# A change to a kernel

A Trainium2 kernel in Tile for eight cores. Each change is traced through the code before it is run; then its result is given, and at the end why.

## The inputs

From the reference program:

~~~python
D_MODEL = 1024
BATCH = 1
SEQ = 2048
DEPTH = 1
N_MEM = 256
MIX_WIDTH = D_MODEL
CONV_WIDTH = MIX_WIDTH // 2
CONV_GROUPS = 8
CONV_K = 3
GLA_HEADS = 4
GLA_DV = (MIX_WIDTH - CONV_WIDTH) // GLA_HEADS
GLA_DK = GLA_DV // 2
GLA_K_TOTAL = GLA_HEADS * GLA_DK
GLA_V_TOTAL = GLA_HEADS * GLA_DV
GLA_LOWRANK = 16
GLA_GATE_NORM = 16.0
GLA_CHUNK = 64
XA_HEADS = 4
XA_HEAD_DIM = D_MODEL // XA_HEADS
D_FF = 4 * D_MODEL
EPS = 1e-6
SPLITS = [CONV_WIDTH, CONV_WIDTH, CONV_WIDTH,
          GLA_K_TOTAL, GLA_K_TOTAL, GLA_V_TOTAL, GLA_V_TOTAL,
          GLA_LOWRANK, GLA_LOWRANK]
W_IN_COLS = int(sum(SPLITS))
kernel_name = "hybrid_conv_gla_memxattn_encoder_block"
_drawn_inputs = setup_float32
def setup_float32(seed: int = 0) -> dict:
    key = jax.random.key(0)
    ks = jax.random.split(key, 24)
    L, D = DEPTH, D_MODEL
    nrm = lambda k, shape, fan_in: jax.random.normal(k, shape, jnp.float32) * (fan_in ** -0.5)
    gain = lambda k, shape: 1.0 + 0.01 * jax.random.normal(k, shape, jnp.float32)
    bias = lambda k, shape: 0.1 * jax.random.normal(k, shape, jnp.float32)
    return {
        "x": jax.random.normal(ks[0], (BATCH, SEQ, D), jnp.float32),
        "mem": jax.random.normal(ks[1], (BATCH, N_MEM, D), jnp.float32),
        "mix_norm": gain(ks[2], (L, D)),
        "w_in": nrm(ks[3], (L, D, W_IN_COLS), D),
        "conv_w": nrm(ks[4], (L, CONV_K, CONV_WIDTH), CONV_K),
        "conv_norm": gain(ks[5], (L, CONV_WIDTH)),
        "w_af": nrm(ks[6], (L, GLA_LOWRANK, GLA_K_TOTAL), GLA_LOWRANK),
        "b_af": bias(ks[7], (L, GLA_K_TOTAL)),
        "w_ab": nrm(ks[8], (L, GLA_LOWRANK, GLA_K_TOTAL), GLA_LOWRANK),
        "b_ab": bias(ks[9], (L, GLA_K_TOTAL)),
        "gla_norm": gain(ks[10], (L, GLA_DV)),
        "w_out": nrm(ks[11], (L, MIX_WIDTH, D), MIX_WIDTH),
        "xa_norm": gain(ks[12], (L, D)),
        "mem_norm": gain(ks[13], (L, D)),
        "w_xq": nrm(ks[14], (L, D, D), D),
        "w_xkv": nrm(ks[15], (L, D, 2 * D), D),
        "w_xo": nrm(ks[16], (L, D, D), D),
        "mlp_norm": gain(ks[17], (L, D)),
        "w_up": nrm(ks[18], (L, D, D_FF), D),
        "w_down": nrm(ks[19], (L, D_FF, D), D_FF),
        "final_norm": gain(ks[20], (D,)),
    }
def setup_float32(seed=0):
    import zlib
    import numpy as np
    out = dict(_drawn_inputs(seed))
    spreads = {}
    factors = {'mix_norm': 4.293,
     'conv_norm': 8.0,
     'b_af': 5.133,
     'b_ab': 4.993,
     'gla_norm': 8.0,
     'xa_norm': 8.0,
     'mem_norm': 8.0,
     'mlp_norm': 7.247,
     'final_norm': 5.925}
    for name, (base, spread) in spreads.items():
        noise = np.random.default_rng([zlib.crc32(name.encode()), seed]).standard_normal(out[name].shape)
        drawn = base * np.exp(spread * noise) if base else spread * noise
        out[name] = __import__('jax').numpy.asarray(drawn.astype(out[name].dtype))
    for name, factor in factors.items():
        out[name] = (out[name] * factor).astype(out[name].dtype)
    return out
def setup_inputs():
    return {k: jnp.asarray(v).astype(jnp.bfloat16) for k, v in setup_float32(0).items()}
~~~

## The kernel

This version passes the check below. Parts that the changes do not touch are left out, as marked.

~~~python
import numpy as np
import concourse.bass as bass
import concourse.tile as tile
from concourse import mybir
from concourse.libnrt import PhysicalAddress, get_dma_mask_from_physical, logical_to_physical_core_id
BF = mybir.dt.bfloat16
F32 = mybir.dt.float32
FH = mybir.dt.float16
AF = mybir.ActivationFunctionType
OP = mybir.AluOpType
AX = mybir.AxisListType
ET = mybir.EngineType
EPS = 1e-6
# ... lines 14 to 20 stand in the diff
    nc = tc.nc
    V, S, G, PE = nc.vector, nc.scalar, nc.gpsimd, nc.tensor
    out = outs[0] if isinstance(outs, (list, tuple)) else outs
    pid = nc.partition_id()
    import ml_dtypes
    bf = ml_dtypes.bfloat16
    sidx = np.arange(128)[:, None]
    cidx = np.arange(128)[None, :]
    u16 = lambda a: np.ascontiguousarray(a).view(np.uint16)
    cst_np = np.concatenate([
        u16(np.eye(128, dtype=np.float16)), u16(np.eye(128, dtype=bf)), u16(np.ones((128, 128), dtype=bf)),
        u16(np.kron(np.eye(2), np.ones((64, 64))).astype(bf)),
        (sidx <= cidx).astype(np.uint16),
# ... lines 34 to 58 stand in the diff
        es.enter_context(tc.manual_schedule(engines={ET.PE, ET.Activation, ET.DVE, ET.Pool, ET.SP}))
# ... lines 60 to 66 stand in the diff
        ident, ones, blk1 = (ck[:, i * 128:i * 128 + 128].bitcast(BF) for i in (1, 2, 3))
        maskt = ck[:, 512:640]
# ... lines 69 to 76 stand in the diff
        def rows(ap1d):
            return ap1d.rearrange("(k p) -> k p", p=128)
        S.dma_start(out=prow[0:8, :], in_=rows(ins["mix_norm"][0]))
        wab = cst.tile([33, 512], BF, name="wab")
        V.memset(wab[:], 0.0)
        epst = cst.tile([128, 1], F32, name="epst")
        V.memset(epst[:], EPS)
        lnst = cst.tile([128, 1], F32, name="lnst")
        V.memset(lnst[:], -float(np.log(16.0)))
        S.dma_start(out=wab[0:16, 0:256], in_=ins["w_af"][0])
        S.dma_start(out=wab[16:32, 256:512], in_=ins["w_ab"][0])
        S.preload_act_table_set("natural_log_exp_and_others")
# ... lines 89 to 95 stand in the diff
                src = src.rearrange("j d -> (j d)")
# ... lines 97 to 104 stand in the diff
            t = wp.tile([128, n], BF, tag="w", name="w_" + key)
            v = t[:].rearrange("p (k n) -> p k n", k=k1 - k0)
            eng.dma_start(out=v, in_=W[key][:, k0:k1, c0:c1])
            return v
        wlr = cst.tile([128, 8, 32], BF, name="wlr")
        nc.sync.dma_start(out=wlr[:], in_=W["w_in"][:, :, 3072:3104])
        w_qk = wchunk("w_in", 0, 8, 1536, 2048)
        memt = big.tile([128, 2, 1024], BF, tag="k4", bufs=8, name="memt")
# ... lines 113 to 131 stand in the diff
        def warm_up(n):
            for i in range(n):
                PE.matmul(pw[:], lhsT=warm[:, 0:128], rhs=warm[:], start=True, stop=True)
        warm_up(9)
        gf = cst.tile([128, 64], F32, name="gf")
        g_mix, g_mem, g_conv, g_gla = gf[:, 0:8], gf[:, 12:20], gf[:, 32:36], gf[:, 36:37]
        g_xa, g_mlp = gf[:, 37:45], gf[:, 45:53]
        def sumsq(xap, n, width, on_act):
            junk = wk.tile([128, 1024], BF, tag="w2k", name="junk", bufs=6)
            ss = wk.tile([128, 1], F32, tag="ss", name="ss", bufs=4)
            if on_act:
                S.activation(junk[:n, :width], xap, AF.Square, accum_out=ss[:n])
            else:
                V.scalar_tensor_tensor(junk[:n, :width], xap, 1.0, xap, OP.mult, OP.mult, accum_out=ss[:n])
            return ss
        def rstd(ss, n, width):
            S.activation(ss[:n], ss[:n], AF.Ln, scale=1.0 / width, bias=epst[:n])
            S.activation(ss[:n], ss[:n], AF.Exp, scale=-0.5)
        def trans_T(xs):
            pa_, pb_ = psum([128, 5, 128], FH), psum([128, 3, 128], FH)
            for k in range(8):
                PE.transpose(pa_[:, k, :] if k < 5 else pb_[:, k - 5, :], xs[:, k * 128:k * 128 + 128], idh)
            return pa_, pb_
        def evac_T(p, dst, g):
            V.tensor_tensor(dst[:, 0:5, :], p[0][:], bcast(g[:, 0:5], 128), OP.mult)
            for k in range(5, 8):
                S.activation(dst[:, k, :], p[1][:, k - 5, :], AF.Copy, scale=g[:, k:k + 1])
        hT = big.tile([128, 8, 258], FH, tag="k4", bufs=8, name="hT")
        ss0 = sumsq(xt[:, 0, :], 128, 1024, True)
        ss1 = sumsq(xt[:, 1, :], 128, 1024, False)
        p_g = psum([128, 8], BF)
        PE.transpose(p_g[:], prow[:], ident[0:8, 0:8])
        V.tensor_copy(gf[:, 0:8], p_g[:])
        warm_up(5)
        rstd(ss0, 128, 1024)
        rstd(ss1, 128, 1024)
        xs_, px = [], []
        for b, ss in ((0, ss0), (1, ss1)):
            xs = wk.tile([128, 1024], FH, tag="w2k", name="xs", bufs=6)
            V.tensor_scalar(xs[:], xt[:, b, :], ss[:], None, OP.mult)
            px.append(trans_T(xs))
# ... lines 173 to 178 stand in the diff
        own = lambda k: hT[:, k, 1:257]
        full = lambda k: hT[:, k, :]
        plr = psum([32, 256])
        proj(plr[:], wlr, 0, 32, own)
        lr = big.tile([33, 256], BF, name="lr")
        V.memset(lr[32:33, :], 1.0)
        S.copy(lr[0:32, :], plr[:])
        pk = psum([128, 2, 256])
        proj(pk[:, 0, :], w_qk, 256, 128, own)
        s16 = 1.0 / 16.0
# ... lines 189 to 198 stand in the diff
        S.activation(la[:, 0, :], pz[0][:], AF.Abs)
        V.tensor_scalar(mn[:, 0, :], pz[0][:], 0.0, None, OP.min)
        S.activation(la[:, 1, :], pz[1][:], AF.Abs)
        S.activation(la[:, 0, :], la[:, 0, :], AF.Exp, scale=-1.0)
        S.activation(la[:, 1, :], la[:, 1, :], AF.Exp, scale=-1.0)
        mss[0] = sumsq(memt[:, 0, :], 128, 1024, False)
        S.activation(la[:, 0, :], la[:, 0, :], AF.Ln, bias=1.0)
        S.activation(la[:, 1, :], la[:, 1, :], AF.Ln, bias=1.0)
        for b in range(2):
            V.tensor_tensor(lah[:, b, :], mn[:, b, :], la[:, b, :], OP.subtract)
        mss[1] = sumsq(memt[:, 1, :], 128, 1024, False)
        kT = big.tile([128, 2, 256], FH, name="kT")
        qT = big.tile([128, 2, 256], FH, name="qT")
        S.copy(kT[:], pk[:])
        pq = psum([128, 2, 256])
        for t in range(2):
            proj(pq[:, t, :], w_qk, t * 128, 128, own)
        vt = big.tile([128, 2, 512], FH, name="vt")
        pv_ = [psum([128, 512]) for b in range(2)]
        def vproj(b, k0, k1):
            for k in range(k0, k1):
                PE.matmul(pv_[b][:], lhsT=hT[:, k, 1 + b * 128:129 + b * 128], rhs=w_v[:, k, :], start=(k == 0), stop=(k == 7))
        vproj(0, 0, 4)
        ppc = [psum([128, 4, 128]) for dd in range(2)]
        phs = psum([128, 8, 2])
        for dd in range(2):
            for t in range(2):
                for b in range(2):
                    fs = slice(dd * 256 + t * 128, dd * 256 + t * 128 + 128)
                    PE.matmul(ppc[dd][:, t * 2 + b, :], lhsT=lah[:, b, fs], rhs=cum[dd], start=True, stop=True)
                    PE.matmul(phs[:, dd * 4 + t * 2 + b, :], lhsT=lah[:, b, fs], rhs=halves, start=True, stop=True)
        ek = big.tile([128, 4, 256], F32, tag="k4", bufs=8, name="ek")
        eq = big.tile([128, 4, 256], F32, tag="k4", bufs=8, name="eq")
        kd = big.tile([128, 4, 256], BF, name="kd")
        qd = big.tile([128, 4, 256], BF, name="qd")
        kd8 = kd[:].rearrange("p i (b t) -> p (i b) t", b=2)
        a12 = cst.tile([128, 8, 2], F32, name="a12")
        a1, a2 = a12[:, :, 0], a12[:, :, 1]
        dcy = cst.tile([128, 8], F32, name="dcy")
        hs_ = cst.tile([128, 8, 2], F32, name="hs_")
        def edir(dst, dd, sign):
            S.activation(dst[:, dd * 2:dd * 2 + 2, :].rearrange("p a b -> p (a b)"), ppc[dd][:].rearrange("p a b -> p (a b)"),
                         AF.Exp, scale=s16 * sign * (1 - 2 * dd))
        for dd in range(2):
            edir(ek, dd, -1)
# ... lines 244 to 264 stand in the diff
        S.copy(vt[:, 0, :], pv_[0][:])
        S.copy(kdt[:, 4:8, :], pkt[1][:])
        S.copy(vt[:, 1, :], pv_[1][:])
        V.tensor_copy(kdt[:, 0:4, :], pkt[0][:])
        mT = big.tile([128, 8, 256], FH, tag="k4", bufs=8, name="mT")
# ... lines 270 to 280 stand in the diff
            edir(eq, dd, 1)
            sl = slice(dd * 2, dd * 2 + 2)
            G.tensor_tensor(qd[:, sl, :], qT[:], eq[:, sl, :], OP.mult)
        U = big.tile([128, 8, 128], F32, tag="k4", bufs=8, name="U")
        payf = big.tile([128, 264], F32, name="pay")
        pay = payf[:, 0:256].bitcast(BF)
        logd = payf[:, 256:264]
        G.memset(logd[:, 4:8], 0.0)
        V.tensor_reduce(logd[:, 0:4], hs_[:].rearrange("p (i b) h -> p i (b h)", b=2), AX.X, OP.add)
        for dd in range(2):
            pu = psum([128, 4, 128])
            for j in range(4):
                i = dd * 4 + j
                t, b = j // 2, j % 2
                for e in range(2):
                    h = t * 2 + e
                    PE.matmul(pu[e * 64:e * 64 + 64, j, :], lhsT=kdt[:, i, e * 64:e * 64 + 64],
                              rhs=vt[:, b, h * 128:h * 128 + 128], start=True, stop=True)
            usc = a2 if dd == 0 else a1
            V.tensor_tensor(U[:, dd * 4:dd * 4 + 4, :], pu[:], bcast(usc[:, dd * 4:dd * 4 + 4], 128), OP.mult)
            for t in range(2):
                i0 = dd * 4 + t * 2
# ... lines 303 to 313 stand in the diff
            fill = iter(fill)
            def step(n=3):
                for _, f in zip(range(n), fill):
                    f()
            pcu = psum([128, 258])
            proj(pcu[:], w_cu, t * 128, 128, full)
            cu = wk.tile([128, 258], FH, tag="w1k", name="cu", bufs=8)
            S.copy(cu[:], pcu[:])
            pcc = psum([128, 258])
            proj(pcc[:], w_cc, t * 128, 128, full)
            step()
            hp = wk.tile([128, 258], F32, tag="w1k", name="hp", bufs=8)
            V.tensor_tensor(hp[:], pcc[:], cu[:], OP.mult)
            step()
            acc = wk.tile([128, 256], F32, tag="w1k", name="acc", bufs=8)
            V.tensor_scalar(acc[:], hp[:, 0:256], gf[:, 20 + t:21 + t], None, OP.mult)
            step()
            V.scalar_tensor_tensor(acc[:], hp[:, 1:257], gf[:, 24 + t:25 + t], acc[:], OP.mult, OP.add)
            step()
            V.scalar_tensor_tensor(acc[:], hp[:, 2:258], gf[:, 28 + t:29 + t], acc[:], OP.mult, OP.add)
            step(99)
            pcb = psum([128, 256])
            proj(pcb[:], w_cb, t * 128, 128, own)
            if t % 2 == 0:
                conv_yc[t // 2] = wk.tile([128, 2, 256], F32, tag="w2k", name="yc", bufs=6)
            V.tensor_tensor(conv_yc[t // 2][:, t % 2, :], pcb[:], acc[:], OP.mult)
# ... lines 340 to 345 left out
        def conv_norm(h):
            yc, sq = conv_yc[h], csq[h]
            pss = psum([128, 512])
            PE.matmul(pss[:], lhsT=blk1, rhs=sq[:].rearrange("p a b -> p (a b)"), start=True, stop=True)
            l = wk.tile([128, 2, 256], F32, tag="w2k", name="rl", bufs=6)
            lf = l[:].rearrange("p a b -> p (a b)")
            S.activation(lf, pss[:], AF.Ln, scale=1.0 / 64, bias=epst[:])
            S.activation(lf, lf, AF.Exp, scale=-0.5)
            for t2 in range(2):
                t = h * 2 + t2
# ... lines 356 to 370 stand in the diff
            for t2 in range(2):
                proj(pg[:, t2, :], w_g, (h * 2 + t2) * 128, 128, own)
            e_ = wk.tile([128, 2, 256], F32, tag="w2k", name="eg", bufs=6)
            S.activation(e_[:], pg[:], AF.Exp, scale=-1.0)
            S.activation(e_[:], e_[:], AF.Ln, bias=1.0)
            S.activation(e_[:], e_[:], AF.Exp, scale=-1.0)
            V.scalar_tensor_tensor(sg[:, h * 2:h * 2 + 2, :], pg[:], g_gla, e_[:], OP.mult, OP.mult)
        po = [None, None]
        def intra(e):
            sl = slice(e * 64, e * 64 + 64)
            pa = [psum([128, 2, 2, 128]) for dd in range(2)]
            for dd in (1, 0):
                for b in range(2):
                    for t in range(2):
                        PE.matmul(pa[dd][:, b, t, :], lhsT=kd8[sl, dd * 4 + t * 2 + b, :],
                                  rhs=qd[sl, dd * 2 + t, b * 128:b * 128 + 128], start=True, stop=True)
            at = wk.tile([128, 2, 2, 128], FH, tag="w1k", name="at", bufs=8)
            S.copy(at[:], pa[1][:])
            V.copy_predicated(at[:].rearrange("p b t c -> p (b t) c"), maskt.unsqueeze(1).to_broadcast([128, 4, 128]),
                              pa[0][:].rearrange("p b t c -> p (b t) c"))
            return at
        def intra_o(e, ats):
            po[e] = psum([128, 2, 2, 128], name=f"po{e}")
            for b in range(2):
                for t in range(2):
                    h = t * 2 + e
                    first = b == 0 and t == 0
                    PE.matmul(po[e][:, t, b, :], lhsT=vt[:, b, h * 128:h * 128 + 128], rhs=ats[:, b, t, :],
                              start=first, stop=False, skip_group_check=not first)
        Sst = big.tile([128, 4, 128], F32, name="Sst")
        Sb = big.tile([128, 8, 128], BF, name="Sb")
        wgt = cst.tile([128, 32], F32, name="wgt")
        def weights():
            lall = cst.tile([128, 32], F32, name="lall")
            incl = cst.tile([128, 32], F32, name="incl")
            ld = rallf[:, :, 256:260]
            lall3 = lall[:].rearrange("p (i j) -> p i j", j=8)
            incl3 = incl[:].rearrange("p (i j) -> p i j", j=8)
            pm3 = pmt[:, 0:32].rearrange("p (i j) -> p i j", j=8)
            V.tensor_tensor(lall3, ld.rearrange("p j i -> p i j"), pm3, OP.mult)
            V.tensor_tensor_scan(incl[:], cfk[:], lall[:], 0.0, OP.mult, OP.add)
            V.tensor_tensor(lall3[:, 0:2, :], incl3[:, 0:2, 7:8].to_broadcast([128, 2, 8]), incl3[:, 0:2, :], OP.subtract)
            V.tensor_tensor(lall3[:, 2:4, :], incl3[:, 2:4, :], lall3[:, 2:4, :], OP.subtract)
            S.activation(wgt[:], lall[:], AF.Exp, scale=s16)
            V.tensor_tensor(wgt[:], wgt[:], pmt[:, 0:32], OP.mult)
        def diags(i):
            def one(n, j):
                V.tensor_scalar(dgw[:, i * 7 + n, :], idh, wgt[:, i * 8 + j:i * 8 + j + 1], None, OP.mult)
# ... lines 419 to 437 stand in the diff
                for t in range(2):
                    for dd in range(2):
                        PE.matmul(po[e][:, t, b, :], lhsT=Sb[sl, dd * 4 + t * 2 + b, :],
                                  rhs=qd[sl, dd * 2 + t, b * 128:b * 128 + 128], start=False, stop=(dd == 1),
                                  skip_group_check=not (b == 0 and t == 0))
# ... lines 443 to 446 left out
        def gla_out(e, sq):
            pof = po[e][:].rearrange("p t b c -> p (t b c)")
            pss = psum([128, 512])
            PE.matmul(pss[:], lhsT=ones, rhs=sq[:], start=True, stop=True)
            l = wk.tile([128, 512], F32, tag="w2k", name="rl", bufs=6)
            S.activation(l[:], pss[:], AF.Ln, scale=1.0 / 128, bias=epst[:])
            S.activation(l[:], l[:], AF.Exp, scale=-0.5)
            on = wk.tile([128, 2, 256], FH, tag="w1k", name="on", bufs=8)
# ... lines 455 to 471 stand in the diff
        V.tensor_copy(gf[:, 36:53], p_g[:, 0:17])
# ... lines 473 to 487 stand in the diff
        h2 = big.tile([128, 8, 256], BF, tag="k4", bufs=8, name="h2")
        sq1 = big.tile([128, 8, 256], BF, tag="k4", bufs=8, name="sq1")
        pwo = {}
        def wout_part(b, h, ks, first=False, last=False):
            bs = slice(b * 128, b * 128 + 128)
            if first:
                pwo[b, h] = psum([128, 4, 128], name=f"pwo{b}{h}")
            p = pwo[b, h]
            for m in range(4):
                mm = h * 4 + m
                if first:
                    PE.matmul(p[:, m, :], lhsT=xt[:, b, mm * 128:mm * 128 + 128], rhs=ident, start=(m == 0), stop=False,
                              skip_group_check=m > 0)
                for k in ks:
                    PE.matmul(p[:, m, :], lhsT=w_o[k // 4][:, k % 4, mm * 128:mm * 128 + 128], rhs=yT[:, k, bs],
# ... lines 503 to 516 left out
        for b in range(2):
            bs = slice(b * 128, b * 128 + 128)
            for h in range(2):
                wout_part(b, h, (5, 7), last=True)
                p = pwo[b, h]
                hs = slice(h * 4, h * 4 + 4)
                V.tensor_tensor(h2[:, hs, bs], p[:], bcast(g_xa[:, hs], 128), OP.mult)
                S.activation(sq1[:, hs, bs], p[:], AF.Square)
                S.copy(x1[:, hs, bs], p[:])
# ... lines 526 to 542 stand in the diff
                PE.matmul(pst[:, 0:1], lhsT=sq1[:, k, half(b)], rhs=ones[:, 0:1], start=(k == 0), stop=(k == 7))
            rq[b] = wk.tile([128, 2], F32, tag="rq", name="rq")
# ... lines 545 to 562 stand in the diff
            hs = slice(h2_ * 2, h2_ * 2 + 2)
            V.tensor_reduce(mx[b][:, hs], p[:], AX.X, OP.max)
            V.tensor_scalar(mx[b][:, hs], mx[b][:, hs], rq[b][:, 1:2], None, OP.mult)
            for e in range(2):
                h = h2_ * 2 + e
                S.activation(pr[b][:, h, :], p[:, e, :], AF.Exp, bias=mx[b][:, h:h + 1], scale=rq[b][:, 0:1], accum_out=sm[b][:, h:h + 1])
        def softnorm(b):
            V.reciprocal(sm[b][:], sm[b][:])
            for h in range(4):
                V.tensor_scalar(pr[b][:, h, :], pr[b][:, h, :], sm[b][:, h:h + 1], None, OP.mult)
        def pT(b):
            ppt = [psum([128, 4, 128], BF) for i in range(2)]
            prT[b] = wk.tile([128, 8, 128], BF, tag="w2k", name="prT", bufs=6)
            for h in range(4):
                for mt in range(2):
# ... lines 578 to 599 stand in the diff
            S.copy(x2b[:, hs, bs], x2[:, hs, bs])
            S.activation(sq2[:, hs, bs], x2[:, hs, bs], AF.Square)
        actt = [big.tile([128, 16, 256], BF, tag="k8" + "ab"[i], name=f"act{i}") for i in range(2)]
        def relu2(p, dst):
            ru = wk.tile([128, 512], BF, tag="w1k", name="ru", bufs=8)
            S.activation(ru[:], p[:].rearrange("p a b -> p (a b)"), AF.Relu)
            r3 = ru[:].rearrange("p (a b) -> p a b", a=p.shape[1])
            V.tensor_tensor(dst, r3, r3, OP.mult)
        upp = {}
        def up_half(c, b, m0, m1):
            if m0 == 0:
                upp[c, b] = psum([128, 4, 128], name="upp")
            p = upp[c, b]
            for m in range(m0, m1):
# ... lines 614 to 646 stand in the diff
                for m in range(2):
                    proj(p[:, m, :], w_up[c], (mp * 2 + m) * 128, 128, lambda k: h3[:, k, :])
                j = c * 4 + mp * 2
                relu2(p, actt[j // 16][:, j % 16:j % 16 + 2, :])
            if c == 2:
                for b in range(2):
                    pst = psum([128, 2])
                    for k in range(8):
                        PE.matmul(pst[:, 0:1], lhsT=sq2[:, k, half(b)], rhs=ones[:, 0:1], start=(k == 0), stop=(k == 7))
                    V.tensor_scalar(r2[:, b:b + 1], pst[:, 0:1], 1.0 / 1024, EPS, OP.mult, OP.add)
                    pt = psum([128, 8, 128], BF)
                    for k in range(8):
                        PE.transpose(pt[:, k, :], x2b[:, k, half(b)], ident)
                    S.copy(x2t[:, b, :], pt[:].rearrange("p a b -> p (a b)"))
                V.reciprocal(r2[:], r2[:])
        ex.close()
        fin = big.tile([128, 2, 1024], BF, tag="k4", bufs=8, name="fin")
        gat = [big.tile([128, 8, 1024], BF, tag="k16" + "ab"[b], name=f"gat{b}") for b in range(2)]
        ov = out[0].rearrange("(r b p) d -> b p r d", r=8, b=2)
        cc = es.enter_context(tc.collective(replica_groups=GROUPS, shared_outs=[gat[0][:], gat[1][:]], sems=5))
        def gather(b, parts):
            for arm in tc.SwitchCoreId([ET.Pool, ET.SP], n=512):
                me = arm.logical % 8
                dst = logical_to_physical_core_id(arm.logical % 128 - me, arm.node_id_4, trn_type="TRN2")
                pa = PhysicalAddress.from_phys(dst)
                free = get_dma_mask_from_physical(arm.pa.phys, dst)
                eng = [e for e in range(16) if free >> e & 1][:NENG]
                for c0, c1, sem in parts:
                    cc.remote_dma(gat[b][:, me, c0:c1], fin[:, b, c0:c1], remote_sem=cc.sems[sem], pid=pa.pnc,
                                  routing_id=pa.rid, dma_engine_mask=sum(1 << e for e in eng))
                if me == 0:
                    for c0, c1, sem in parts:
                        cc.wait_inc(cc.sems[sem], 8 * NENG, acquire=[gat[b][:, :, c0:c1]])
# ... lines 680 to 712 left out
~~~

## The check

Each version is built for the chip and then run in the instruction-level simulator with its race detector on. The run must end, and the outputs must be finite and agree with the reference within bounds. A version can fail by a data race, a semaphore race, a deadlock, NaN or inf, wrong values, a read of memory that it has not written, or a refusal by the build. The simulator fills memory that was never written with NaN and refuses most reads of bytes that still belong to an earlier tile. Tile gives a tile its slot at its first write; tiles of one tag take their slots in the order in which the code first writes them, while other ready work may be reordered; a deadlock over slots is found when the kernel is built.

## Change 1, to the kernel above

~~~diff
--- before.py
+++ after.py
@@ -14,7 +14,13 @@
 NENG = 8
 GROUPS = [list(range(8))]
 def input_shard_spec():
-    return {}
+    r = ("core_a", "core_b", "hbm")
+    return {
+        "x": (None, r, None),
+        "w_xkv": (None, None, r),
+        "w_xq": (None, r, None),
+        "w_xo": (None, None, r),
+    }
 def bcast(ap, n):
     return ap.unsqueeze(len(ap.shape)).to_broadcast(list(ap.shape) + [n])
 def kernel(tc, ins, outs):
@@ -34,25 +40,25 @@
         u16(((sidx <= cidx) * 1.0 - (sidx < 64)).astype(np.float16)),
         u16(((sidx < cidx) * 1.0 - (sidx < 64)).astype(np.float16)),
         u16(np.concatenate([sidx < 64, sidx >= 64], axis=1).astype(np.float16))], axis=1)
-    pm = np.zeros((8, 128, 36), np.float32)
+    pm = np.zeros((8, 128, 48), np.float32)
     for r in range(8):
         for j in range(8):
             pm[r, :, 0 + j] = j < r
             pm[r, :, 8 + j] = j < r
             pm[r, :, 16 + j] = j > r
             pm[r, :, 24 + j] = j > r
-        pm[r, 0, 32] = r > 0
-        pm[r, 1, 32] = r < 7
+            pm[r, :, 32 + j] = j == r - 1
+            pm[r, :, 40 + j] = j == r + 1
     t_cst = nc.inline_tensor(cst_np, name="cstk")
     t_pm = nc.inline_tensor(pm, name="cpm")
     x = ins["x"][0]
     mem = ins["mem"][0]
     W = {k: ins[k][0].rearrange("(k p) n -> p k n", p=128)
-         for k in ("w_in", "w_out", "w_xq", "w_xkv", "w_xo", "w_up", "w_down")}
+         for k in ("w_in", "w_out", "w_xkv", "w_xo", "w_up", "w_down")}
     from contextlib import ExitStack
     with ExitStack() as es:
         cst = es.enter_context(tc.tile_pool(name="cst", bufs=1))
-        wp = es.enter_context(tc.tile_pool(name="wp", bufs=8))
+        wp = es.enter_context(tc.tile_pool(name="wp", bufs=6))
         big = es.enter_context(tc.tile_pool(name="big", bufs=1))
         wk = es.enter_context(tc.tile_pool(name="wk", bufs=2))
         ps = es.enter_context(tc.tile_pool(name="ps", bufs=8, space=bass.MemoryType.PSUM))
@@ -60,7 +66,6 @@
         def psum(shape, dt=F32, name="bank"):
             return ps.tile(shape, dt, tag="bank", name=name)
         xt = big.tile([128, 2, 1024], BF, tag="k4", bufs=8, name="xt")
-        xh = big.tile([2, 1024], BF, name="xh")
         ck = cst.tile([128, 898], mybir.dt.uint16, name="ck")
         S.dma_start(out=ck[:], in_=t_cst[:])
         idh = ck[:, 0:128].bitcast(FH)
@@ -69,8 +74,7 @@
         cum = [ck[:, 640 + dd * 128:768 + dd * 128].bitcast(FH) for dd in range(2)]
         halves = ck[:, 896:898].bitcast(FH)
         for b in range(2):
-            nc.sync.dma_start(out=xt[:, b, :], in_=x[bass.ds(pid * 256 + b * 128, 128), :])
-        xv = x.rearrange("(r t) d -> r t d", r=8)
+            nc.sync.dma_start(out=xt[:, b, :], in_=x[b * 128:b * 128 + 128, :])
         prow = cst.tile([8, 128], BF, name="prow")
         prow2 = cst.tile([24, 128], BF, name="prow2")
         prow3 = cst.tile([17, 128], BF, name="prow3")
@@ -89,7 +93,7 @@
         off = 0
         G.dma_start(out=wab[32:33, 0:256], in_=ins["b_af"][0:1, :])
         G.dma_start(out=wab[32:33, 256:512], in_=ins["b_ab"][0:1, :])
-        pmt = cst.tile([128, 36], F32, name="pmt")
+        pmt = cst.tile([128, 48], F32, name="pmt")
         for nm, n in (("mem_norm", 8), ("conv_w", 12), ("conv_norm", 4), ("gla_norm", 1), ("xa_norm", 8), ("mlp_norm", 8)):
             src = ins[nm][0]
             if nm == "conv_w":
@@ -97,8 +101,6 @@
             G.dma_start(out=prow2[off:off + n, :] if off < 24 else prow3[off - 24:off - 24 + n, :], in_=rows(src))
             off += n
             if nm == "conv_norm":
-                G.dma_start(out=xh[0:1, :], in_=xv[bass.ds((pid + 7) % 8, 1), 255, :])
-                G.dma_start(out=xh[1:2, :], in_=xv[bass.ds((pid + 1) % 8, 1), 0, :])
                 G.dma_start(out=pmt[:], in_=t_pm[bass.ds(pid, 1), :, :].rearrange("a p f -> (a p) f"))
         def wchunk(key, k0, k1, c0, c1, eng=nc.sync):
             n = (k1 - k0) * (c1 - c0)
@@ -113,19 +115,28 @@
         nc.sync.dma_start(out=memt[:], in_=mem.rearrange("(b p) d -> p b d", p=128))
         w_v = wchunk("w_in", 0, 8, 2048, 2560)
         wkv = cst.tile([128, 8, 256], BF, name="wkv")
-        nc.sync.dma_start(out=wkv[:, :, 0:128], in_=W["w_xkv"][:, :, bass.ds(pid * 128, 128)])
-        nc.sync.dma_start(out=wkv[:, :, 128:256], in_=W["w_xkv"][:, :, bass.ds(pid * 128 + 1024, 128)])
+        nc.sync.dma_start(out=wkv[:], in_=W["w_xkv"])
         w_cu = wchunk("w_in", 0, 8, 1024, 1536)
         w_cc = wchunk("w_in", 0, 8, 512, 1024)
         w_cb = wchunk("w_in", 0, 8, 0, 512)
+        wqs = big.tile([128, 1024], BF, name="wqs")
+        nc.sync.dma_start(out=wqs[:], in_=ins["w_xq"][0])
+        wos = big.tile([128, 8, 128], BF, name="wos")
+        nc.sync.dma_start(out=wos[:], in_=W["w_xo"])
         cfk = cst.tile([128, 32], F32, name="cfk")
         V.memset(cfk[:], 1.0)
         V.memset(cfk[:, 0:32:8], 0.0)
         rallf = big.tile([128, 8, 264], F32, tag="k8a", name="rall")
         rall = rallf[:].bitcast(BF)
         kva = big.tile([128, 8, 512], FH, tag="k8b", name="kva")
+        wqk = big.tile([128, 8, 1024], BF, tag="k16a", name="wqk")
+        vwo = big.tile([128, 8, 8, 128], BF, name="vwo")
+        halg = big.tile([128, 8, 16], FH, name="halg")
         ex = ExitStack()
-        cc = ex.enter_context(tc.collective(replica_groups=GROUPS, shared_outs=[rallf[:], kva[:]], sems=2))
+        cc = ex.enter_context(tc.collective(replica_groups=GROUPS, shared_outs=[rallf[:], kva[:], halg[:], wqk[:], vwo[:]], sems=5))
+        def share(dst, src, i):
+            inc = cc.remote_dma_broadcast_einops(dst, src, remote_sem=cc.sems[i], repeat="R p f -> S p R f")
+            cc.wait_inc(cc.sems[i], inc, acquire=[dst])
         warm = cst.tile([128, 512], BF, name="warm")
         V.memset(warm[:], 0.0)
         pw = psum([128, 512])
@@ -173,6 +184,9 @@
         warm_up(5)
         for b in range(2):
             evac_T(px[b], hT[:, :, 1 + b * 128:129 + b * 128], g_mix)
+        hal = big.tile([128, 8, 2], FH, name="hal")
+        G.tensor_copy(hal[:], hT[:, :, 1:257:255])
+        share(halg[:], hal[:].rearrange("p k s -> p (k s)"), 2)
         def proj(p_ap, w, c0, n, rhs, nk=8):
             for k in range(nk):
                 PE.matmul(p_ap, lhsT=w[:, k, c0:c0 + n], rhs=rhs(k), start=(k == 0), stop=(k == nk - 1))
@@ -189,10 +203,9 @@
         pz = [psum([128, 512]) for b in range(2)]
         for b in range(2):
             PE.matmul(pz[b][:], lhsT=lr[:, b * 128:b * 128 + 128], rhs=wab[:], start=True, stop=True)
-        gw = big.tile([128, 8, 512], F32, tag="k16a", name="gw")
+        gw = wp.tile([128, 4, 512], F32, tag="w", name="gw")
         la, mn = gw[:, 0:2, :], gw[:, 2:4, :]
-        dgw = gw[:, 4:8, :].rearrange("p a b -> p (a b)").bitcast(FH).rearrange("p (j c) -> p j c", c=128)
-        lah = big.tile([128, 2, 512], FH, name="lah")
+        lah = big.tile([128, 2, 512], FH, tag="u2", name="lah")
         proj(pk[:, 1, :], w_qk, 384, 128, own)
         mss = [None, None]
         V.tensor_scalar(mn[:, 1, :], pz[1][:], 0.0, None, OP.min)
@@ -244,21 +257,17 @@
             V.tensor_tensor(kd[:, dd * 2:dd * 2 + 2, :], kT[:], ek[:, dd * 2:dd * 2 + 2, :], OP.mult)
         S.copy(hs_[:], phs[:])
         S.activation(a12[:], hs_[:], AF.Exp, scale=s16)
-        ssh = sumsq(xh[:], 2, 1024, True)
         rstd(mss[0], 128, 1024)
         rstd(mss[1], 128, 1024)
-        rstd(ssh, 2, 1024)
         mxs = []
         for b in range(2):
             xs = wk.tile([128, 1024], FH, tag="w2k", name="xs", bufs=6)
             V.tensor_scalar(xs[:], memt[:, b, :], mss[b][:], None, OP.mult)
             mxs.append(xs)
         V.tensor_tensor(dcy[:], a1, a2, OP.mult)
-        xhs = big.tile([2, 1024], FH, name="xhs")
-        V.tensor_scalar(xhs[:], xh[:], ssh[:2], pmt[0:2, 32:33], OP.mult, OP.mult)
         vproj(0, 4, 8)
         vproj(1, 0, 8)
-        kdt = big.tile([128, 8, 128], BF, name="kdt")
+        kdt = big.tile([128, 8, 128], BF, tag="v2", name="kdt")
         pkt = [psum([128, 4, 128], BF) for dd in range(2)]
         for i in range(8):
             PE.transpose(pkt[i // 4][:, i % 4, :], kd8[:, i, :], ident)
@@ -270,11 +279,7 @@
         p_g = psum([128, 24], BF)
         PE.transpose(p_g[:], prow2[:], ident[0:24, 0:24])
         pm_ = [trans_T(mxs[0])]
-        p_h = psum([128, 8, 2], FH)
-        for k in range(8):
-            PE.transpose(p_h[:, k, :], xhs[:, k * 128:k * 128 + 128], idh[0:2, 0:2])
         V.tensor_copy(gf[:, 12:36], p_g[:])
-        V.tensor_tensor(hT[:, :, 0:258:257], p_h[:], bcast(g_mix, 2), OP.mult)
         S.activation(qT[:], pq[:], AF.Copy, scale=0.125)
         evac_T(pm_[0], mT[:, :, 0:128], g_mem)
         for dd in range(2):
@@ -303,11 +308,15 @@
                 near, far = (i0, i0 + 1) if dd == 0 else (i0 + 1, i0)
                 o = (dd * 2 + t) * 128
                 V.scalar_tensor_tensor(pay[:, o:o + 128], U[:, near, :], dcy[:, far:far + 1], U[:, far, :], OP.mult, OP.add)
-        inc = cc.remote_dma_broadcast_einops(rallf[:], payf[:], remote_sem=cc.sems[0], repeat="R p f -> S p R f")
-        cc.wait_inc(cc.sems[0], inc, acquire=[rallf[:]])
-        w_g = wchunk("w_in", 0, 8, 2560, 3072, G)
+        share(rallf[:], payf[:], 0)
         pm_.append(trans_T(mxs[1]))
         evac_T(pm_[1], mT[:, :, 128:256], g_mem)
+        hgv = halg[:].rearrange("p r (k s) -> p s k r", s=2)
+        hsel = big.tile([128, 2, 8, 8], F32, name="hsel")
+        for sd in range(2):
+            V.tensor_tensor(hsel[:, sd], hgv[:, 1 - sd], pmt[:, 32 + sd * 8:40 + sd * 8].unsqueeze(1).to_broadcast([128, 8, 8]), OP.mult)
+        with nc.allow_low_precision(reason="one nonzero term"):
+            V.tensor_reduce(hT[:, :, 0:258:257].rearrange("p k s -> p s k"), hsel[:], AX.X, OP.add)
         yT = big.tile([128, 8, 256], FH, tag="k4", bufs=8, name="yT")
         conv_yc = [None, None]
         def conv_mm(t, fill=()):
@@ -356,15 +365,39 @@
                 V.scalar_tensor_tensor(yT[:, t, :], yc[:, t2, :], g_conv[:, t:t + 1], l[:, t2, :], OP.mult, OP.mult)
         def mem_kv():
             kv = big.tile([128, 512], FH, name="kv")
-            pkm = psum([128, 512])
-            proj(pkm[:, 0:256], wkv, 0, 128, lambda k: mT[:, k, :])
-            for b in range(2):
-                for k in range(8):
-                    PE.matmul(pkm[:, 256 + b * 128:384 + b * 128], lhsT=mT[:, k, b * 128:b * 128 + 128], rhs=wkv[:, k, 128:256],
-                              start=(k == 0), stop=(k == 7))
-            S.copy(kv[:], pkm[:])
-            inc = cc.remote_dma_broadcast_einops(kva[:], kv[:], remote_sem=cc.sems[1], repeat="R p f -> S p R f")
-            cc.wait_inc(cc.sems[1], inc, acquire=[kva[:]])
+            pkm = psum([128, 2, 256])
+            for t in range(2):
+                proj(pkm[:, t, :], wkv, t * 128, 128, lambda k: mT[:, k, :])
+            S.copy(kv[:], pkm[:].rearrange("p t m -> p (t m)"))
+            share(kva[:], kv[:], 1)
+        kT_ = lambda j: kva[:, j // 2, (j % 2) * 256:(j % 2) * 256 + 256]
+        vT_ = lambda j, mt: kva[:, 4 + j // 2, (j % 2) * 256 + mt * 128:(j % 2) * 256 + mt * 128 + 128]
+        wqT = big.tile([128, 8, 128], BF, name="wqT")
+        def wq_T():
+            p = psum([128, 8, 128], BF)
+            for k in range(8):
+                PE.transpose(p[:, k, :], wqs[:, k * 128:k * 128 + 128], ident)
+            S.copy(wqT[:], p[:])
+        def fold_qk():
+            o = big.tile([128, 1024], BF, tag="u2", name="wqko")
+            for hp in range(2):
+                p = psum([128, 2, 256])
+                for e in range(2):
+                    for kk in range(2):
+                        j = (hp * 2 + e) * 2 + kk
+                        PE.matmul(p[:, e, :], lhsT=wqT[:, j, :], rhs=kT_(j), start=(kk == 0), stop=(kk == 1))
+                S.copy(o[:, hp * 512:hp * 512 + 512], p[:].rearrange("p a b -> p (a b)"))
+            share(wqk[:], o[:], 3)
+        def fold_vo():
+            o = big.tile([128, 8, 128], BF, tag="v2", name="vwoo")
+            for hp in range(2):
+                p = psum([128, 4, 128])
+                for i in range(4):
+                    h, mt = hp * 2 + i // 2, i % 2
+                    for kk in range(2):
+                        PE.matmul(p[:, i, :], lhsT=vT_(h * 2 + kk, mt), rhs=wos[:, h * 2 + kk, :], start=(kk == 0), stop=(kk == 1))
+                S.copy(o[:, hp * 4:hp * 4 + 4, :], p[:])
+            share(vwo[:].rearrange("p r t n -> p r (t n)"), o[:].rearrange("p t n -> p (t n)"), 4)
         sg = big.tile([128, 4, 256], FH, name="sg")
         def gate(h):
             pg = psum([128, 2, 256])
@@ -419,19 +452,25 @@
             return [lambda n=n, j=j: one(n, j) for n, j in enumerate(range(0, 7) if i < 2 else range(1, 8))]
         pS = []
         def combine():
-            p = psum([128, 4, 128])
-            pS.append(p)
-            for i in range(4):
-                for n, j in enumerate(range(0, 7) if i < 2 else range(1, 8)):
-                    PE.matmul(p[:, i, :], lhsT=dgw[:, i * 7 + n, :], rhs=rall[:, j, i * 128:i * 128 + 128],
-                              start=(n == 0), stop=(n == 6))
-        def states(i):
-            dd = i // 2
+            for dd in range(2):
+                p = psum([128, 2, 128])
+                pS.append(p)
+                for t in range(2):
+                    i = dd * 2 + t
+                    for n, j in enumerate(range(0, 7) if i < 2 else range(1, 8)):
+                        PE.matmul(p[:, t, :], lhsT=dgw[:, i * 7 + n, :], rhs=rall[:, j, i * 128:i * 128 + 128],
+                                  start=(n == 0), stop=(n == 6))
+        def states(dd):
             ssc = a1 if dd == 0 else a2
-            n0, n1 = (i * 2, i * 2 + 1) if dd == 0 else (i * 2 + 1, i * 2)
-            V.scalar_tensor_tensor(Sst[:, i, :], pS[0][:, i, :], dcy[:, n0:n0 + 1], U[:, n0, :], OP.mult, OP.add)
-            S.activation(Sb[:, n0, :], pS[0][:, i, :], AF.Copy, scale=ssc[:, n0:n0 + 1])
-            S.activation(Sb[:, n1, :], Sst[:, i, :], AF.Copy, scale=ssc[:, n1:n1 + 1])
+            for t in range(2):
+                i = dd * 2 + t
+                n0 = i * 2 if dd == 0 else i * 2 + 1
+                V.scalar_tensor_tensor(Sst[:, i, :], pS[dd][:, t, :], dcy[:, n0:n0 + 1], U[:, n0, :], OP.mult, OP.add)
+            for t in range(2):
+                i = dd * 2 + t
+                n0, n1 = (i * 2, i * 2 + 1) if dd == 0 else (i * 2 + 1, i * 2)
+                S.activation(Sb[:, n0, :], pS[dd][:, t, :], AF.Copy, scale=ssc[:, n0:n0 + 1])
+                V.tensor_scalar(Sb[:, n1, :], Sst[:, i, :], ssc[:, n1:n1 + 1], None, OP.mult)
         def inter(e):
             sl = slice(e * 64, e * 64 + 64)
             for b in range(2):
@@ -455,17 +494,20 @@
             V.tensor_tensor(on[:].rearrange("p a b -> p (a b)"), pof, l[:], OP.mult)
             V.tensor_tensor(yT[:, 4 + e:8:2, :], on[:], sg[:, e:4:2, :], OP.mult)
         conv_mm(0)
-        conv_mm(1)
         mem_kv()
-        w_o = [wchunk("w_out", 0, 4, 0, 1024, G), wchunk("w_out", 4, 8, 0, 1024, G)]
+        w_g = wchunk("w_in", 0, 8, 2560, 3072, G)
+        w_o = [wchunk("w_out", 0, 4, 0, 1024, G)]
         gfin = cst.tile([128, 1024], BF, name="gfin")
         G.dma_start(out=gfin[:], in_=ins["final_norm"][:].unsqueeze(0).to_broadcast([128, 1024]))
-        w_q2 = [wchunk("w_xq", 0, 8, 512 * i, 512 * i + 512, G) for i in range(2)]
-        w_xo = [wchunk("w_xo", 0, 8, 512 * i, 512 * i + 512, G) for i in range(2)]
+        dgt = big.tile([128, 28, 128], FH, tag="k16b", name="dgt")
+        dgw = dgt[:]
+        w_o.append(wchunk("w_out", 4, 8, 0, 1024))
         w_up = [wchunk("w_up", 0, 8, 512 * i, 512 * i + 512) for i in range(8)]
-        w_dn = [wchunk("w_down", 4 * i, 4 * i + 4, 0, 1024) for i in range(8)]
+        w_dn = [wchunk("w_down", 4 * i, 4 * i + 4, 0, 1024) for i in range(6)]
+        conv_mm(1)
         conv_sq(0)
         weights()
+        wq_T()
         conv_mm(2, diags(0) + diags(1))
         p_g = psum([128, 18], BF)
         PE.transpose(p_g[:, 0:17], prow3[:], ident[0:17, 0:17])
@@ -473,15 +515,17 @@
         conv_norm(0)
         conv_mm(3, diags(2) + diags(3))
         at0 = intra(0)
+        at1 = intra(1)
         conv_sq(1)
+        fold_qk()
         gate(0)
         combine()
-        for i in range(4):
-            states(i)
-        at1 = intra(1)
-        gate(1)
+        fold_vo()
+        states(0)
+        states(1)
         conv_norm(1)
         intra_o(0, at0)
+        gate(1)
         intra_o(1, at1)
         xx = big.tile([128, 16, 256], F32, tag="k16b", name="xx")
         x1, x2 = xx[:, 0:8, :], xx[:, 8:16, :]
@@ -526,17 +570,10 @@
         x2b = big.tile([128, 8, 256], BF, tag="k4", bufs=8, name="x2b")
         h3 = big.tile([128, 8, 256], BF, tag="k4", bufs=8, name="h3")
         sq2 = big.tile([128, 8, 256], BF, tag="k4", bufs=8, name="sq2")
-        oT = big.tile([128, 8, 256], BF, tag="k4", bufs=8, name="oT")
-        q2 = big.tile([128, 8, 256], BF, tag="k4", bufs=8, name="q2")
         x2t = big.tile([128, 2, 1024], BF, tag="k4", bufs=8, name="x2t")
         r2 = cst.tile([128, 2], F32, name="r2")
         rq, pr, mx, sm, psc, ppt, prT = {}, {}, {}, {}, {}, {}, {}
         half = lambda b: slice(b * 128, b * 128 + 128)
-        def xq(b, h):
-            p = psum([128, 4, 128])
-            for m in range(4):
-                proj(p[:, m, :], w_q2[h], m * 128, 128, lambda k: h2[:, k, half(b)])
-            S.copy(q2[:, h * 4:h * 4 + 4, half(b)], p[:])
         def stat(b):
             pst = psum([128, 2])
             for k in range(8):
@@ -545,18 +582,17 @@
             S.activation(rq[b][:, 1:2], pst[:, 0:1], AF.Ln, scale=1.0 / 1024, bias=epst[:])
             S.activation(rq[b][:, 0:1], rq[b][:, 1:2], AF.Exp, scale=-0.5, bias=lnst[:])
             V.tensor_scalar(rq[b][:, 1:2], rq[b][:, 0:1], -1.0, None, OP.mult)
-        def scores(b, h2_, soft=True):
-            if h2_ == 0:
+        def scores(b, h2_, k0=0, k1=8):
+            if h2_ == 0 and k0 == 0:
                 pr[b] = wk.tile([128, 4, 256], BF, tag="w2k", name="pr", bufs=6)
                 mx[b] = wk.tile([128, 4], F32, tag="mx", name="mx")
                 sm[b] = wk.tile([128, 4], F32, tag="sm", name="sm")
-            p = psum([128, 2, 256])
-            psc[b, h2_] = p
-            for e in range(2):
-                h = h2_ * 2 + e
-                for t in range(2):
-                    PE.matmul(p[:, e, :], lhsT=q2[:, h * 2 + t, half(b)], rhs=kva[:, h * 2 + t, 0:256], start=(t == 0), stop=(t == 1))
-            if soft:
+            if k0 == 0:
+                psc[b, h2_] = psum([128, 2, 256])
+            p = psc[b, h2_][:].rearrange("p a b -> p (a b)")
+            for k in range(k0, k1):
+                PE.matmul(p, lhsT=h2[:, k, half(b)], rhs=wqk[:, k, h2_ * 512:h2_ * 512 + 512], start=(k == 0), stop=(k == 7))
+            if k1 == 8:
                 softmax(b, h2_)
         def softmax(b, h2_):
             p = psc[b, h2_]
@@ -578,22 +614,16 @@
                     PE.transpose(ppt[h // 2][:, (h % 2) * 2 + mt, :], pr[b][:, h, mt * 128:mt * 128 + 128], ident)
             for i in range(2):
                 V.tensor_copy(prT[b][:, i * 4:i * 4 + 4, :], ppt[i][:])
-        def pv(b):
-            for hh in range(2):
-                p = psum([128, 4, 128])
-                for m in range(4):
-                    j = hh * 4 + m
-                    for mt in range(2):
-                        PE.matmul(p[:, m, :], lhsT=kva[:, j, 256 + mt * 128:384 + mt * 128], rhs=prT[b][:, (j // 2) * 2 + mt, :],
-                                  start=(mt == 0), stop=(mt == 1))
-                if hh == 0:
-                    S.copy(oT[:, hh * 4:hh * 4 + 4, half(b)], p[:])
-                else:
-                    V.tensor_copy(oT[:, hh * 4:hh * 4 + 4, half(b)], p[:])
-        def xo(b, h):
-            p = psum([128, 4, 128])
-            for m in range(4):
-                proj(p[:, m, :], w_xo[h], m * 128, 128, lambda k: oT[:, k, half(b)])
+        pxo = {}
+        def xo(b, h, m0=0, m1=4):
+            if m0 == 0:
+                pxo[b, h] = psum([128, 4, 128], name="pxo")
+            p = pxo[b, h]
+            for m in range(m0, m1):
+                for k in range(8):
+                    PE.matmul(p[:, m, :], lhsT=vwo[:, h * 4 + m, k, :], rhs=prT[b][:, k, :], start=(k == 0), stop=(k == 7))
+            if m1 < 4:
+                return
             hs, bs = slice(h * 4, h * 4 + 4), half(b)
             V.tensor_tensor(x2[:, hs, bs], p[:], x1[:, hs, bs], OP.add)
             V.tensor_tensor(h3[:, hs, bs], x2[:, hs, bs], bcast(g_mlp[:, hs], 128), OP.mult)
@@ -614,33 +644,30 @@
                 proj(p[:, m, :], w_up[c], m * 128, 128, lambda k: h3[:, k, half(b)])
             if m1 == 4:
                 relu2(p, actt[0][:, c * 4:c * 4 + 4, half(b)])
-        xq(0, 0)
         stat(0)
-        xq(0, 1)
-        xq(1, 0)
         scores(0, 0)
         scores(0, 1)
+        stat(1)
+        scores(1, 0)
         softnorm(0)
-        xq(1, 1)
-        scores(1, 0, False)
-        stat(1)
+        scores(1, 1, 0, 4)
         pT(0)
-        scores(1, 1, False)
-        softmax(1, 0)
-        softmax(1, 1)
-        pv(0)
+        scores(1, 1, 4, 8)
         softnorm(1)
         xo(0, 0)
+        xo(0, 1, 0, 3)
         pT(1)
-        xo(0, 1)
-        pv(1)
-        up_half(0, 0, 0, 2)
+        xo(0, 1, 3, 4)
         xo(1, 0)
-        up_half(0, 0, 2, 4)
+        up_half(0, 0, 0, 4)
         xo(1, 1)
         up_half(1, 0, 0, 4)
         up_half(0, 1, 0, 4)
         up_half(1, 1, 0, 4)
+        wd67 = big.tile([128, 8, 1024], BF, tag="vwo", name="wd67")
+        for i in range(2):
+            nc.sync.dma_start(out=wd67[:, i * 4:i * 4 + 4, :], in_=W["w_down"][:, 24 + i * 4:28 + i * 4, :])
+            w_dn.append(wd67[:, i * 4:i * 4 + 4, :])
         for c in range(2, 8):
             for mp in range(2):
                 p = psum([128, 2, 256])
~~~

### Trace

1. Hunks in order.
- `input_shard_spec`: `x`, `w_xkv`, `w_xq` and `w_xo` become per-core shards.
- `pm`/`pmt` widen from 36 to 48 columns; `wp` goes from 8 to 6 slots; `xh`, `xhs` and `xv` go.
- New tiles are `wqs`, `wos`, `wqk` (tag k16a), `vwo`, `halg`, `hal`, `hsel`, `wqT`, `dgt` (k16b) and `wd67` (tag vwo). `gw` moves to tag w, `lah`/`wqko` share u2, and `kdt`/`vwoo` share v2.
- `sems=5`, with `share` on indices 0 to 4.
- The halo comes by exchange. The Q weight is folded with K, and V with the output weight.
- `combine`/`states` use two banks.
- The issue order of the conv, gate and intra calls and of the weight loads changes.
- Scores, `xo` and the tail order are rewritten; `w_dn[6:8]` come from `wd67`.

2. Shards. `x` has 256 rows per core, and `x[b * 128:b * 128 + 128, :]` covers 0 to 255. `w_xkv` has 2048/8 = 256 columns, so `wkv` [128,8,256] matches. `w_xq` has 128 rows, matching `wqs` [128,1024]. `w_xo` has 128 columns, matching `wos` [128,8,128]. `W` drops `w_xq`, and the printed readers of it are gone too.

3. Halo. `hT[:, :, 1:257:255]` picks columns 1 and 256, after both `evac_T` calls wrote them. The layout is (k s), so `hgv[:, 1]` holds last rows and `hgv[:, 0]` first rows. For sd=0 the mask is `pmt[:, 32:40]`, j == r-1, times last rows, into column 0. For sd=1 it is j == r+1 times first rows, into column 257. On r=0 the mask is all zero, giving the zero padding. Shapes: `hsel[:, sd]` is [128,8,8], the reduction gives [128,2,8], and the output view `p s k` matches. The fp16 output is inside `allow_low_precision`. `conv_mm(0)` reads `full` only after this write.

4. Does each semaphore have one user? halg uses 2, rall 0, kva 1, wqk 3 and vwo 4, each shared once, with `cc.wait_inc(cc.sems[i], inc, acquire=[dst])`. No two streams share a count. The sources `hal`, `payf`, `kv`, `wqko` and `vwoo` are not rewritten afterwards.

5. K layout. Rank R<4 holds K columns 256R to 256R+255; `kv[:, t*256...]` is block t. `kT_(j)` reads rank j//2, half j%2: j=0 gives rank 0 half 0, j=5 rank 2 half 1, j=7 rank 3 half 1. `wqT[:, j, :]` is [f, d], so the matmul gives [d, m] summed over kk. Rank R's d block lands at `wqk[:, R, :]`. `scores` uses `h2[:, k]` with `wqk[:, k, h2_*512...]`, 512 fp32 columns, exactly one bank. Head h2_*2+e sits at e*256, as `softmax` reads it.

6. V layout. `vT_(h*2+kk, mt)` reads rank 4+h, half kk, and gives [f, m]. With `wos[:, h*2+kk, :]` the output is [m, n] at index hp*4+i = h*2+mt. For h=3, mt=1: hp=1, i=3, index 7. `prT` also has index h*2+mt, and `vwo[:, mm, k, :]` selects output block mm. Both contractions agree.

7. Does bf16 `wqk` lose too much on the large logits? It replaces the bf16 rounding of the former `q2`; `h2` was already bf16. The error is of the same order.

8. Split groups. `scores(1, 1, 0, 4)` starts at k=0, and `scores(1, 1, 4, 8)` resumes the same `psc[1, 1]` bank without a start. The transposes between go to other banks. `xo(0, 1, 0, 3)` leaves three finished groups; m=3 then starts and clears bits of the bank. The Trainium skill's PSUM page says that clears bits and not data, and nothing accumulates on those columns again.

9. Order of the tail. `stat(0)` precedes `scores(0, *)`, and `stat(1)` precedes `scores(1, 0)`. `softnorm(0)` follows both softmaxes of b=0, and `softnorm(1)` those of b=1. `xo(0, 0)` needs `prT[0]`, from `pT(0)`; `xo(1, 0)` follows `pT(1)`. `up_half(0, 0, 0, 4)` comes after `xo(0, 1, 3, 4)`, so `h3` half 0 is whole.

10. Could six `w` slots lock? First writes: w_qk, w_v, w_cu, w_cc, w_cb, gw fill six. Then w_g, w_o0, w_o1 take the slots of w_qk, w_v and gw, all freed before the conv matmuls. w_up[0..2] wait for `conv_mm(3)`, w_up[3] for `gate(1)`, w_up[4..5] for `wout_part`. w_up[6] and [7] follow w_up[0] and [1], consumed in the `up_half` calls. w_dn[0..5] follow w_up[2..7], consumed in the c loop. The `wd67` loads come after these on SP, and no up projection needs them. No cycle forms.

11. Is `wd67` loaded over live `vwo`? The last reader is `xo(1, 1)`, traced before the tile. The remote writes of all ranks are counted by the wait on semaphore 4, which precedes that read, so none arrives later. Tile orders the DMA behind those matmuls. Sizes agree: 8·8·128·2 = 8·1024·2 = 16384 B, and the default tag is the name `vwo`.

12. Other slots. `dgt` is last read in `combine`, before `xx` is written. `wqk` is last read in `scores`, before `gat0`. Removing `oT` and `q2` eases k4. PSUM: two `intra` calls use four banks; `pS` adds two beside one or two of gate or fold. Under eight.

13. Space per partition, printed tiles. big: k4 8·4128 = 33024; k8a 8448, k8b 8192; k16a and k16b 32768; vwo 16384; u2 and v2 4096; the rest (lr 512, kT/qT 2048, vt 2048, kd/qd 4096, pay 1056, Sst/Sb 4096, kv 1024, sg 2048, wqs/wos/wqT 6144, halg/hal/hsel 800) 23872. Sum 126784. wp 49152. wk: 12288 + 8·1056 + about 320 = 21056. cst about 12512. Total near 209504 against about 212800, about 3.2 KiB free. The lines left out may hold small tiles; the total cannot be closed fully. The net growth is near 2.9 KiB.

14. Operands. The Pool copy reads and writes SBUF only. `wqs` transposes write bf16 PSUM, 8·128·2 = 2048 B, one bank. `dgw` is bound before `diags` runs. `states` gives n0=0,2 for dd=0 and 5,7 for dd=1, with n1 the other block.

15. Weighing. No printed line yields a fault. The riskiest new access is the `wd67` load into the `vwo` slot, closed by the semaphore 4 wait and the `xo(1, 1)` reads before it. The remaining doubt is the tight space and the unseen lines. The forecast is a pass.

Verdict before the run: it passes the check (chance of passing: 77 in 100).

### Result

The version passed the check.

## Why change 1 passed

A near version deadlocked:

~~~text
concourse.bass_interp.DeadlockException: Deadlock detected!
Tile w_w_down_568 (needed by I-569, InstDMACopy from kernel.py::109) is waiting for a slot of tag 'w' of pool 'wp' (bufs=6); all of that tag's slots are held by w_w_down_556, w_w_down_558, w_w_down_560, w_w_down_562, w_w_down_564, w_w_down_566.
If the tiles on a line above must be live at the same time, raise bufs= for their tag or give some of them another tag.
Core 0, ins I-571, InstDMACopy from kernel.py::109 deadlocked waiting for instruction I-569, InstDMACopy from kernel.py::109 to start in instruction I-571
[cut]
~~~

From that version to this one:

~~~diff
--- before.py
+++ after.py
@@ -504,5 +504,5 @@
         w_o.append(wchunk("w_out", 4, 8, 0, 1024))
         w_up = [wchunk("w_up", 0, 8, 512 * i, 512 * i + 512) for i in range(8)]
-        w_dn = [wchunk("w_down", 4 * i, 4 * i + 4, 0, 1024) for i in range(8)]
+        w_dn = [wchunk("w_down", 4 * i, 4 * i + 4, 0, 1024) for i in range(6)]
         conv_mm(1)
         conv_sq(0)
@@ -665,4 +665,8 @@
         up_half(0, 1, 0, 4)
         up_half(1, 1, 0, 4)
+        wd67 = big.tile([128, 8, 1024], BF, tag="vwo", name="wd67")
+        for i in range(2):
+            nc.sync.dma_start(out=wd67[:, i * 4:i * 4 + 4, :], in_=W["w_down"][:, 24 + i * 4:28 + i * 4, :])
+            w_dn.append(wd67[:, i * 4:i * 4 + 4, :])
         for c in range(2, 8):
             for mp in range(2):
~~~

The easiest place to break is the `wp` pool, cut to `bufs=6` while eight `w_up` and six of the eight `w_down` chunks still pass through it. The line that keeps it right is `for i in range(6)` on `w_dn`. The last two chunks load into `wd67`, whose `tag="vwo"` is outside pool `wp`.

The near version used `range(8)`. Its message names six `w_w_down` tiles (556 to 566) holding all six slots of tag `w`. The seventh, `w_w_down_568`, needed by I-569, waits for one, and I-571 waits for I-569. All up weights had then released their slots. The down projection's lines are left out, but the message implies that none of the first six could be released before the seventh was loaded. Tile's build reports this, so no program reaches a chip. The rule is in the message: a tile needing a slot waits until a holder releases it.

In the passing version w_dn[0..5] take the slots of w_up[2..7], and nothing further asks for a `w` slot. `wd67` (16384 bytes) overlays `vwo`, whose last reader is `xo(1, 1)`, earlier in the code. Those reads wait on the semaphore 4 count, so every peer's push has landed by then.

The trace in hindsight. The forecast was right. Steps 10 and 11 decided it: step 10 runs six slots through sixteen up and down chunks less the two in `wd67`, and step 11 shows the overlay on `vwo` is free.

Step 13 is false in one figure: "The net growth is near 2.9 KiB". Recounted: `wqs`, `wos`, `wqT` add 6144 bytes, the halo tiles 800, `pmt` 32 (its 144 bytes, padded to 160, become 192); `xh` and `xhs` remove 4096; `wp` and `vwo` cancel. That is 2880 bytes, about 2.8 KiB.

Step 12's bank total, "Under eight", and step 7's "same order" were estimates; step 13's total could not count what the left-out lines hold. The pass settles that the build fits, the banks suffice and the values agree within bounds.

To carry over. When a change cuts a pool's `bufs`, count the loads of that tag in code order against the slots that earlier readers release, and check that weights which must be live together fit; for a chunk moved to another tag, check that slot's last reader and any remote writes to it.
